# A change to a kernel

A Trainium2 kernel in raw Bass. Each change is traced through the code before it is run; then its result is given, and at the end why.

## The inputs

From the reference program:

~~~python
D_MODEL = 1024
BATCH = 1
SEQ = 512
DEPTH = 1
DEC_BATCH = 1
DEC_SEQ = 64
PAST_LEN = 512
CHUNK = 64
HEAD_DIM = 64
A_HEADS = 8
A_KV_HEADS = 2
A_GROUP = A_HEADS // A_KV_HEADS
WINDOW = 128
WIN_CHUNKS = WINDOW // CHUNK
B_HEADS = 4
D_FF = 2816
ROPE_THETA = 10000.0
RMS_EPS = 1e-6
Q_BLOCK = 128
A_Q_COLS = A_HEADS * HEAD_DIM
A_KV_COLS = A_KV_HEADS * HEAD_DIM
B_QK_COLS = 2 * B_HEADS * HEAD_DIM
B_V_COLS = B_HEADS * 2 * HEAD_DIM
IN_COLS = A_Q_COLS + 2 * A_KV_COLS + 2 * B_QK_COLS + B_V_COLS
MIX_WIDTH = A_Q_COLS + B_V_COLS
SCALE = HEAD_DIM ** -0.5
NEG = -1e30
kernel_name = "hybrid_swa_sink_diff_attn_macaron_step"
~~~

The reference program's inputs, by name, type and shape:

~~~text
x_prompt: float32 [1, 512, 1024]
x_sample: float32 [1, 64, 1024]
cache_a_k: float32 [1, 1, 128, 2, 64]
cache_a_v: float32 [1, 1, 128, 2, 64]
cache_b_k: float32 [1, 1, 512, 8, 64]
cache_b_v: float32 [1, 1, 512, 4, 128]
ffn1_norm: float32 [1, 1024]
ffn1_w_gate: float32 [1, 1024, 2816]
ffn1_w_up: float32 [1, 1024, 2816]
ffn1_w_down: float32 [1, 2816, 1024]
mix_norm: float32 [1, 1024]
w_in: float32 [1, 1024, 2304]
attn_sinks: float32 [1, 8]
lambda_q1: float32 [1, 64]
lambda_k1: float32 [1, 64]
lambda_q2: float32 [1, 64]
lambda_k2: float32 [1, 64]
subln_norm: float32 [1, 128]
w_out: float32 [1, 1024, 1024]
ffn2_norm: float32 [1, 1024]
ffn2_w_gate: float32 [1, 1024, 2816]
ffn2_w_up: float32 [1, 1024, 2816]
ffn2_w_down: float32 [1, 2816, 1024]
final_norm: float32 [1024]
~~~

## The kernel

This version passes the check below. Parts that the changes do not touch are left out, as marked.

~~~python
import concourse.bass as bass
import numpy as np
from concourse import mybir
from contextlib import ExitStack
FP32 = mybir.dt.float32
FP32R = mybir.dt.float32r
ALU = mybir.AluOpType
ACT = mybir.ActivationFunctionType
AX = mybir.AxisListType
P = 128
D_MODEL, D_FF = 1024, 2816
SEQ, DEC = 512, 64
TOK = SEQ + DEC
HALF = TOK // 2
HALF_TILES = -(-HALF // 128)
CHUNK, HEAD = 64, 64
PAST, A_PAST = 512, 128
# ... lines 18 to 21 left out
TAIL_FROM = 2 * PAIRED
TAIL = KF - TAIL_FROM
KH = KD // 2
PAIRS = 4
B_HEADS = 4
SEQ_TILES = SEQ // P
# ... lines 28 to 33 stand in the diff
RAW_WIDTH = 4608
PART = KH * P
PARTS = 7
H_TILES = PAIRED // 2 * PARTS // 2
X_AT = H_TILES - KD
EPS = 1e-6
NEG = -1e30
SCALE = HEAD ** -0.5
LAM_INIT = 0.2
BANK = 512
TILES = ["ka", "qa0", "qa1", "qa2", "qa3"] + [f"{n}b{h}" for h in range(B_HEADS) for n in "kq"]
# ... lines 45 to 66 left out
DOWN_SPLIT = 4
# ... lines 68 to 76 left out
    at = [0, 0, 0]
    run, landed = [None, 0, []], [0] * (RAW_SLOTS + BIG_SLOTS)
    def place(key, n_groups, n_units):
        kind = {"st": "big", "sd": "big", "dn": "dn"}.get(key[0], "small")
# ... lines 81 to 130 left out
B11, B21, B22, Q5, Q7, Q6, Q4 = 4, 5, 6, 0, 1, 2, 3
# ... lines 132 to 141 left out
    kind = key[0]
    if kind == "gu":
        return (SPLIT_LAST, SPLIT_Z, SPLIT_X)[(2 * key[2] + key[3]) % 3]
    if kind in ("oa", "ob") or kind == "qk" and key[1] >= FIRST_TILES:
# ... lines 146 to 148 left out
    kind = key[0]
    if kind == "gu":
        _, ffn, f, part = key
# ... lines 152 to 196 left out
        kind, t, _ = units[n]
# ... lines 198 to 209 left out
    for at, n in enumerate(scored):
        kind, head, i = units[n]
        parts = 2 if kind == "A" else 1
        for part in range(parts):
# ... lines 214 to 282 left out
    kind, _, i = UNITS[n]
    return kind[1:] == "s" or (kind == "A" and i == 1 and part == 1) or (kind == "B" and i == SEQ_TILES - 1)
def hybrid_step(nc, a, o):
    stack = ExitStack()
    with stack:
# ... lines 288 to 298 left out
        ident = sb("ident", [P, P])
        r_col = sb("r_col", [P, 2, 8])
# ... lines 301 to 320 left out
                    comb_flat[:, 4 * PART:4 * PART + (TAIL - DOWN_SPLIT) * P])
        with ExitStack() as att_mem:
            def am(name, shape, dt=FP32):
                return sb(name, shape, dt, att_mem)
            u_hi = am("u_hi", [P, KD, TOK], FP32R)
            u_lo = am("u_lo", [P, KD, TOK], FP32R)
# ... lines 327 to 333 stand in the diff
            q_a = am("q_a", [P, 2, SEQ])
            q_b = am("q_b", [P, 2, SEQ])
            probs_t = am("probs_t", [P, 2, BANK])
            o_b = am("o_b", [P, 2, TOK_TILES, P])
            neg_sink = am("neg_sink", [P, 20])
            sq_o = am("sq_o", [P, TOK_TILES, P])
# ... lines 340 to 346 stand in the diff
            st = am("st", [P, 2, 8, 4])
            ss_o = am("ss_o", [P, 7, 2, 8])
            inv_sum = am("inv_sum", [P, 2, TOK_TILES, 2])
            lam = am("lam", [P, 27])
            mix_lo = am("mix_lo", [P, KD, TOK], FP32R)
        turned, rope_x = ssq, sq
# ... lines 353 to 355 left out
        lvec = small[:, 21:21 + 4 * HEAD].rearrange("p (n d) -> p n d", n=4)
        acc = stack.enter_context(nc.psum_tensor("acc", [P, 8, BANK], FP32))
# ... lines 358 to 365 left out
        cache_in = sem("cache_in")
# ... lines 367 to 411 left out
        zeroed = sem("zeroed")
# ... lines 413 to 421 left out
        probs_t_ready = sem("probs_t_ready")
# ... lines 423 to 429 left out
        ob_turned = sem("ob_turned")
        mixhi_ready = sem("mixhi_ready")
        mix_ready = sem("mix_ready")
        kv_stored = sem("kv_stored")
        k_stored = [sem(f"k_stored{h}") for h in range(B_HEADS)]
# ... lines 435 to 444 left out
        T_BANK, O_BANK = 6, 7
        OUT_BANK = (2, 0, 4, 6, 0, 2, 4, 6)
        V_BANK = [2, 3, 0, 4, 5]
# ... lines 448 to 459 left out
        def width(p):
# ... lines 461 to 468 left out
        def raw_of(ffn, p):
            key, n = period_key(ffn, p), width(p)
# ... lines 471 to 473 left out
        def down_cols(t, d, part):
            first, last = ((0, DOWN_SPLIT), (DOWN_SPLIT, TAIL))[part]
            if d == KD - 2:
                return slots_of(t)[:, first:last, PART - P:PART]
            return t[:, first * P:last * P].rearrange("p (s n) -> p s n", n=P)
# ... lines 479 to 488 left out
        DOWN_BANK = (3, 7)
        def wait_up_free(engine, ffn, f):
            if f % 2:
                engine.wait_ge(h_ready, h_count(ffn, "B", f))
            else:
                engine.wait_ge(h_full, KF * ffn + f + 1)
        def part_cols(n):
            return slice(n * PART, (n + 1) * PART)
        def tile_bank(b):
            return T_BANK if b == 1 else 0
        def tile_users(b):
            name = TILES[b]
# ... lines 501 to 506 stand in the diff
        order_at = {n: i for i, n in enumerate(bank_order)}
        score_at = {n: i for i, n in enumerate(score_order)}
        probs_count = {n: i + 1 + sum(UNITS[x][0] == "A" for x in score_order[:i + 1]) for i, n in enumerate(score_order)}
        leaves = [ROUNDS[e[1]][0] for e in EVENTS if e[0] == "O" and leaves_after(*ROUNDS[e[1]])]
        pieces = [n for e, n in ((e[0], ROUNDS[e[1]][0] if e[0] == "O" else e[1]) for e in EVENTS
                                 if e[0] == "L" or e[0] == "O" and leaves_after(*ROUNDS[e[1]]))
                  if e == "L" or UNITS[n][0][0] == "A"]
        mix_count = {n: i + 1 for i, n in enumerate(pieces)}
        copy_count = {n: i + 1 for i, n in enumerate(n for n in leaves if UNITS[n][0][0] == "B")}
        def wait_outputs_left(pe, n):
            if UNITS[n][0][0] == "A":
# ... lines 518 to 533 left out
        def _(sp):
            def load_block(key, src, width):
                if ROOM[key]:
                    sp.wait_ge(split_ready, ROOM[key])
                sp.dma_start(raw[:, raw_at(key):raw_at(key) + width], src).then_inc(raw_in[LANDING[key][0]], 16)
# ... lines 539 to 549 left out
            def load_ffn(ffn):
# ... lines 551 to 558 left out
                for p in range(N_PERIODS):
# ... lines 560 to 563 left out
                    load_block(period_key(ffn, p), period_weights(ffn, p)[:, 0:3 * width(p)], 3 * width(p))
# ... lines 565 to 575 left out
            sp.dma_start(ident[:], a["ident"]).then_inc(ident_in, 16)
            load_ffn(0)
            def load_first(key):
                if key[0] == "v":
                    load_block(key, a["w_v"][key[1]], V_K * V_HALF)
# ... lines 581 to 585 left out
            sp.dma_start(trig[:], a["trig"]).then_inc(consts_in, 16)
            sp.dma_start(small[:], a["small"]).then_inc(consts_in, 16)
            for key in FIRST_BLOCKS[3:]:
                load_first(key)
            for b in range(len(TILES)):
                if b >= FIRST_TILES:
# ... lines 592 to 598 stand in the diff
                if b == 6:
                    sp.wait_ge(rope_done, 1)
                    sp.wait_ge(v_out, 2 * TOK_TILES)
# ... lines 602 to 612 stand in the diff
                    sp.dma_start(o["bk_p"][h], k_b[:, h % 2, :]).then_inc(k_stored[h], 16)
            for i in range(2 * KH):
                load_block((("oa", "ob")[i // KH], i % KH), a["w_out"][i], KD * P)
                if i == 2:
                    sp.wait_ge(rope_done, len(TILES))
                    h = B_HEADS - 1
# ... lines 619 to 621 left out
            for t in range(2):
                tok = slice(t * HALF, (t + 1) * HALF)
# ... lines 624 to 630 left out
            sp.wait_ge(kv_stored, KV_STORES)
            sp.wait_ge(bs_stored, 16)
            for h in range(B_HEADS):
                sp.wait_ge(k_stored[h], 16)
        @block.tensor
        def _(pe):
            def block_ready(key):
                pe.wait_ge(split_ready, GROUP[key] + 1)
            def feature_products(bank, base, k_in_block, hi, lo, k, first, last, token_halves=(0, 1)):
# ... lines 640 to 646 left out
            def token_sums(norm, bank):
                pe.wait_ge(ssq_added, KD * (norm + 1))
                for tt in range(TOK_TILES):
                    n_tok = P if tt < SEQ_TILES else DEC
# ... lines 651 to 696 left out
            def period_products(ffn, p):
                key = period_key(ffn, p)
                group, snaps = GROUP[key], 4 * (N_PERIODS * ffn + p)
                for n, (banks, c, slot) in enumerate(PRODUCTS):
# ... lines 701 to 704 left out
                    for k in range(k_tiles(p)):
                        if p == 0:
                            pe.wait_ge(c_ready, KH * ffn + k + 1)
                        elif key[0] == "sd" and key[3] == 0:
                            f = PAIRED * key[2] + 2 * k + 1
                            if f == KF - 1:
                                if n in (P1, P5):
                                    pe.wait_ge(h_ready, h_count(ffn, *(("E", f - 1) if n == P1 else ("A", f))))
                            elif n == P1:
                                pe.wait_ge(h_ready, max(h_count(ffn, "A", f), h_count(ffn, "B", f)))
# ... lines 715 to 735 left out
            def wait_down(ffn, d, k):
# ... lines 737 to 739 left out
                if d == KD - 2:
                    pe.wait_ge(h_ready, h_count(ffn, *(("A", KF - 5), ("A", KF - 5), ("A", KF - 3), ("A", KF - 3),
# ... lines 742 to 773 left out
            def final_sums(t):
# ... lines 775 to 778 left out
                for tt in range(HALF_TILES):
                    n_tok = min(P, HALF - tt * P)
# ... lines 781 to 797 left out
            def tile_step(b, k):
                if k == 0:
# ... lines 800 to 802 left out
                    elif b == 2:
                        pe.wait_ge(v_out, TOK_TILES + V_BANK.index(0) + 1)
# ... lines 805 to 821 left out
            for c in range(2):
                for kc in range(2):
                    key = ("v", 2 * c + kc)
                    block_ready(key)
                    for tt in range(TOK_TILES):
                        n_tok = P if tt < SEQ_TILES else DEC
                        if kc == 0:
                            if c == 1:
                                pe.wait_ge(v_out, tt + 1)
# ... lines 831 to 845 left out
            def scores(n):
# ... lines 847 to 851 left out
                if n == 0:
                    pe.wait_ge(v_out, 2 * TOK_TILES)
                if kind in ("As", "Bs"):
                    pe.wait_ge(cache_in, 64)
                if kind == "A":
                    for e in range(2):
                        rows = slice(HEAD * e, HEAD * e + HEAD)
                        for qi in range(2):
                            tile = 2 * i + qi
                            first = max(tile - 1, 0)
                            m = nc.tensor.matmul(
                                acc[:, bank + e, 256 * qi + (P if tile == 0 else 0):256 * (qi + 1)],
                                q_a[rows, t % 2, tile * P:(tile + 1) * P], k_a[rows, first * P:(tile + 1) * P],
                                start=True, stop=True)
                elif kind == "As":
                    m = nc.tensor.matmul(acc[:, bank, 0:A_PAST + DEC], q_diag[:, TILES.index(f"qa{t}") % 2, :],
                                         k_all_a[:], start=True, stop=True)
                elif kind == "B":
                    for e in range(2):
                        rows = slice(HEAD * e, HEAD * e + HEAD)
                        m = nc.tensor.matmul(acc[:, bank + e, 0:(i + 1) * P], q_b[rows, t % 2, i * P:(i + 1) * P],
                                             k_b[rows, t % 2, 0:(i + 1) * P], start=True, stop=True)
# ... lines 874 to 878 left out
            def transposes(r):
                n, part = ROUNDS[r]
                kind, t, i = UNITS[n]
                pe.wait_ge(probs_ready, probs_count[n] - (1 if kind == "A" and part == 0 else 0))
                if r == 0:
                    pe.wait_ge(x_out, 2)
                if r:
                    pe.wait_ge(probs_t_ready, r)
                pr = probs[:, score_at[n] % 2, :]
                if kind == "A":
                    for s in range(1 if i == 0 else 0, 4):
                        m = nc.tensor.transpose(acc[:, T_BANK, s * P:(s + 1) * P],
# ... lines 891 to 905 stand in the diff
                kind, t, i = UNITS[n]
                pe.wait_ge(probs_t_ready, r + 1)
                pt = probs_t[:, r % 2, :]
# ... lines 909 to 939 stand in the diff
                wait_scores_banks(pe, n)
                pe.wait_ge(ob_ready, h + 1)
# ... lines 942 to 949 stand in the diff
                if k % KH == 0:
                    if p or k:
                        pe.wait_ge(oa_added, 2 * p + k // KH)
                    else:
                        pe.wait_ge(x_out, len(TILES))
                if p == 0 and k < KH:
# ... lines 956 to 962 left out
            def ob_step(d, k):
                bank = OUT_BANK[d]
                if k == 0:
# ... lines 966 to 971 left out
                    elif d == 3:
                        pe.wait_ge(probs_t_ready, len(ROUNDS))
# ... lines 974 to 1009 left out
        def _(act):
            def hi_cols(cols, src, key, n_used):
# ... lines 1012 to 1014 left out
                nc.scalar.activation(cols, src, ACT.Copy).then_inc(hi_ready, 1)
            def hi_block(key):
                base, width = split_base(key), block_width(key)
# ... lines 1018 to 1022 left out
            def hi_loaded_sums(ffn, p):
# ... lines 1024 to 1026 left out
                nc.scalar.activation(parts_of(w_hi, P5, P7 - P5, p), loaded_of(ffn, p), ACT.Copy).then_inc(hi_ready, 1)
            def hi_sums(ffn, p):
                act.wait_ge(sum_ready, 2 * (N_PERIODS * ffn + p) + 2)
                act.wait_ge(block_used, former_used(ffn, p, P3))
                nc.scalar.activation(parts_of(w_hi, P6, P3 - P6, p), w_sum[:, :, 0:width(p)], ACT.Copy).then_inc(hi_ready, 1)
# ... lines 1032 to 1037 left out
            def hi_down(ffn, d, part):
                act.wait_ge(down_in, 32 * (2 * ffn + d - (KD - 2) + 1))
                act.wait_ge(block_used, UNIT[("st", ffn, KF - 1)] + ((DOWN_SPLIT, TAIL)[part] if d == KD - 2 else PARTS))
                nc.scalar.activation(down_cols(down_halves(d)[0], d, part), down_src(part), ACT.Copy).then_inc(hi_ready, 1)
# ... lines 1042 to 1045 left out
            def rms(norm, bank):
                act.wait_ge(sum_done, norm + 1)
                nc.scalar.activation(r_col[:, 0, 0:SEQ_TILES], acc[:, bank, 0:SEQ_TILES], ACT.Sqrt,
                                     scale=1.0 / D_MODEL, bias=eps[:, 0:1])
                nc.scalar.activation(r_col[0:DEC, 0, SEQ_TILES:TOK_TILES], acc[0:DEC, bank, SEQ_TILES:TOK_TILES],
                                     ACT.Sqrt, scale=1.0 / D_MODEL, bias=eps[0:DEC, 0:1]).then_inc(rms_done, 1)
            def row_of_roots(norm, bank):
                act.wait_ge(spread, norm + 1)
                nc.scalar.activation(rrow[:, :].rearrange("p (t n) -> p t n", t=2), acc[:, bank:bank + 2, 0:HALF],
                                     ACT.Copy).then_inc(r_ready, 1)
            def u_hi_part(norm, d):
                nc.scalar.activation((u_hi[:, d, :] if norm == 1 else h_hi[:, X_AT + d, :]), res[:, d, :], ACT.Copy,
                                     scale=gains[:, norm, d:d + 1]).then_inc(uhi_ready, 1)
# ... lines 1059 to 1073 left out
            def pair_hi_b(ffn_no, f):
# ... lines 1075 to 1080 left out
                nc.scalar.activation(pair_hi[:, at:at + 2, :], side[:, 6:8, :], ACT.Copy).then_inc(hhi_ready, 1)
            def pair_hi_a(ffn_no, f):
                act.wait_ge(q_ready, KF // 2 * ffn_no + f // 2 + 1)
                at, n = pair_slot(f, Q5), a_parts(f)
                nc.scalar.activation(pair_hi[:, at:at + n, :], side[:, 0:n, :], ACT.Copy).then_inc(hhi_ready, 1)
            def pair_hi_e(ffn_no, f):
                act.wait_ge(h_full, KF * ffn_no + f + 1)
                at = pair_slot(f, B11)
                nc.scalar.activation(pair_hi[:, at:at + 2, :], side[:, 4:6, :], ACT.Copy).then_inc(hhi_ready, 1)
            def comb_hi(ffn_no, j):
# ... lines 1091 to 1093 left out
                nc.scalar.activation(c_hi[:, j, 1:PARTS, :], b[:, 2:PARTS + 1, :], ACT.Copy).then_inc(chi_ready, 1)
            def plain_gate_up(ffn_no, f):
# ... lines 1096 to 1098 left out
                if f + 1 < PLAIN:
# ... lines 1100 to 1107 left out
                    if ffn_no and f == 0:
                        act.wait_ge(k_stored[B_HEADS - 1], 16)
# ... lines 1110 to 1123 left out
            def snap(to, ffn_no, p, n):
# ... lines 1125 to 1127 left out
                scale = (1.0 if key[0] == "st" else 0.5) * (-1.0 if n in (P5, P7) else 1.0)
                nc.scalar.activation(to, acc[:, PRODUCTS[n][0][side_of(p)], 0:HALF], ACT.Copy,
                                     scale=scale).then_inc(snapped, 1)
            def take_c21(ffn_no, p):
# ... lines 1132 to 1134 left out
                nc.scalar.activation(up[:, 0:HALF], acc[:, A_BANK[side_of(p)], 0:HALF], ACT.Copy,
                                     scale=-1.0).then_inc(c21_out, 1)
# ... lines 1137 to 1230 left out
            def next_square(ffn_no, i):
                norm = 2 * ffn_no + 1
                wait_finished(ffn_no, i)
                if i < 2:
                    act.wait_ge(h_ready, h_count(ffn_no, "A", KF - 1))
# ... lines 1236 to 1258 left out
            for c in range(2):
                for kc in range(2):
# ... lines 1261 to 1267 left out
                    if kc == 1:
                        for tt in range(TOK_TILES):
                            n_tok = P if tt < SEQ_TILES else DEC
                            if tt < TOK_TILES - 1:
                                act.wait_ge(v_done, (TOK_TILES - 1) * c + tt + 1)
                            else:
# ... lines 1274 to 1281 stand in the diff
                sl = score_at[n]
                par = sl % 2
                act.wait_ge(max_ready, sl + 1)
                if sl >= 2:
                    act.wait_ge(turned_done, last_round[score_order[sl - 2]] + 1)
                bank = pair(n)
                pr = probs[:, par, :]
                if kind == "A":
                    nc.scalar.activation(st[:, par, 3, :], st[:, par, 2, :], ACT.Exp)
                    for s in range(4):
                        m = nc.scalar.activation(pr[:, 256 * s:256 * (s + 1)],
                                                 acc[:, bank + s // 2, 256 * (s % 2):256 * (s % 2 + 1)], ACT.Exp,
                                                 scale=SCALE, bias=st[:, par, 1, s:s + 1],
                                                 accum_out=st[:, par, 4, s:s + 1])
                elif kind == "As":
                    nc.scalar.activation(st[:, par, 3, 0:1], st[:, par, 2, 0:1], ACT.Exp)
                    m = nc.scalar.activation(pr[:, 0:A_PAST + DEC], acc[:, bank, 0:A_PAST + DEC], ACT.Exp,
                                             scale=SCALE, bias=st[:, par, 1, 0:1], accum_out=st[:, par, 4, 0:1])
                elif kind == "B":
                    for e in range(2):
                        m = nc.scalar.activation(pr[:, BANK * e:BANK * e + (i + 1) * P], acc[:, bank + e, 0:(i + 1) * P],
                                                 ACT.Exp, scale=SCALE, bias=st[:, par, 1, e:e + 1],
                                                 accum_out=st[:, par, 4, e:e + 1])
                else:
                    m = nc.scalar.activation(pr[:, 0:TOK].rearrange("p (c n) -> p c n", c=2),
                                             acc[:, bank:bank + 2, 0:HALF], ACT.Exp,
                                             scale=SCALE, bias=st[:, par, 1, 0:1], accum_out=st[:, par, 4, 0:1])
                m.then_inc(exp_done, 1)
            def copy_turned(r):
                n, part = ROUNDS[r]
                kind, t, i = UNITS[n]
                act.wait_ge(turned_done, r + 1)
# ... lines 1314 to 1329 stand in the diff
                if not leaves_after(n, part):
                    return
                if kind[0] == "B":
                    act.wait_ge(o_done, r + 1)
                    if kind == "Bs":
                        if t >= 2:
                            act.wait_ge(ob_turned, t - 1)
                        nc.scalar.activation(o_b[0:DEC, t % 2, SEQ_TILES, :], acc[0:DEC, O_BANK, 0:P],
                                             ACT.Copy).then_inc(o_copied, 1)
                    else:
                        nc.scalar.activation(o_b[:, t % 2, 0:SEQ_TILES, :],
                                             acc[:, O_BANK, :].rearrange("p (t n) -> p t n", t=SEQ_TILES),
                                             ACT.Copy).then_inc(o_copied, 1)
# ... lines 1343 to 1345 left out
                    rows, tt = (slice(0, DEC), slice(SEQ_TILES, TOK_TILES)) if kind == "Bs" else \
                               (slice(0, P), slice(0, SEQ_TILES))
                    nc.scalar.activation(sq_o[rows, tt, :], o_b[rows, t % 2, tt, :],
                                         ACT.Square).then_inc(o_squared, 1)
            def root(n):
                h = UNITS[n][1]
                act.wait_ge(ss_ready, h + 1)
                nc.scalar.activation(ss_o[:, 3, h % 2, 0:TOK_TILES], ss_o[:, 0, h % 2, 0:TOK_TILES], ACT.Ln,
                                     scale=1.0 / P, bias=eps[:, 0:1]).then_inc(ss_log, 1)
                act.wait_ge(ss_log, h + 1)
                nc.scalar.activation(ss_o[:, 1, h % 2, 0:TOK_TILES], ss_o[:, 3, h % 2, 0:TOK_TILES], ACT.Exp,
                                     scale=-0.5).then_inc(ss_root, 1)
            def mix_hi_b(n):
                h = UNITS[n][1]
                act.wait_ge(ob_turned, h + 1)
# ... lines 1361 to 1363 left out
                nc.scalar.activation(mix_hi[:, PAIRS + h, SEQ:TOK], acc[:, bank + 1, 0:DEC], ACT.Copy,
                                     scale=lam[:, 6:7]).then_inc(mixhi_ready, 1)
# ... lines 1366 to 1378 left out
            act.wait_ge(kv_stored, KV_STORES)
# ... lines 1380 to 1384 left out
            for d in range(Y_GP):
                nc.scalar.activation((gate, up)[d][:], res[:, d, :], ACT.Copy,
                                     scale=gains[:, 3, d:d + 1]).then_inc(y_scaled, 1)
            for t in range(2):
# ... lines 1389 to 1395 left out
                nc.scalar.activation(r_col[:, 0, 0:full], acc[:, FINAL_BANK + t, 0:full], ACT.Sqrt,
                                     scale=1.0 / D_MODEL, bias=eps[:, 0:1])
                left = HALF - full * P
                nc.scalar.activation(r_col[0:left, 0, full:full + 1], acc[0:left, FINAL_BANK + t, full:full + 1],
                                     ACT.Sqrt, scale=1.0 / D_MODEL, bias=eps[0:left, 0:1]).then_inc(rms_done, 1)
                act.wait_ge(spread, 4 + 2 * t)
                nc.scalar.activation(rrow[:, tok], acc[:, COPY_BANK + t, 0:HALF], ACT.Copy).then_inc(final_r, 1)
        @block.vector
        def _(dve):
# ... lines 1405 to 1409 left out
            def lo_cols(cols, src, hi, group):
                dve.wait_ge(hi_ready, group + 1)
                return nc.vector.tensor_tensor(cols, src, hi.bitcast(FP32), ALU.subtract).then_inc(split_ready, 1)
            def lo_block(key):
                base, width = split_base(key), block_width(key)
# ... lines 1415 to 1425 left out
            def lo_a22(ffn, p):
                cols = slots_of(w_lo)[:, P4, 0:width(p)]
# ... lines 1428 to 1452 left out
            nc.vector.memset(r_col[:], 1.0).then_inc(set_up, 1)
# ... lines 1454 to 1481 left out
            def hidden(ffn_no, f):
# ... lines 1483 to 1486 left out
                to = up if f % 2 else h_even
                if f % 2 == 0 and f:
                    dve.wait_ge(h_ready, h_count(ffn_no, "A", f - 1))
                elif ffn_no and f == 0:
                    dve.wait_ge(h_ready, len(H_EVENTS))
                nc.vector.tensor_tensor(to, up, gate[:], ALU.mult).then_inc(h_full, 1)
# ... lines 1493 to 1501 left out
            def pair_lo_b(ffn_no, f):
                dve.wait_ge(hhi_ready, h_count(ffn_no, "B", f))
# ... lines 1504 to 1506 left out
            def pair_lo_a(ffn_no, f):
                dve.wait_ge(q_ready, KF // 2 * ffn_no + f // 2 + 1)
                dve.wait_ge(hhi_ready, h_count(ffn_no, "A", f))
# ... lines 1510 to 1541 left out
            def roots(norm):
                dve.wait_ge(rms_done, norm + 1)
                nc.vector.reciprocal(r_col[:, 1, 0:SEQ_TILES], r_col[:, 0, 0:SEQ_TILES]).then_inc(col_done, 1)
                nc.vector.reciprocal(r_col[0:DEC, 1, SEQ_TILES:TOK_TILES],
                                     r_col[0:DEC, 0, SEQ_TILES:TOK_TILES]).then_inc(col_done, 1)
                dve.wait_ge(ident_in, 16)
                dve.wait_ge(col_done, 2 * norm + 2)
                for tt in range(TOK_TILES):
                    n_tok = P if tt < SEQ_TILES else DEC
# ... lines 1551 to 1693 left out
            def down_out(ffn_no, d):
# ... lines 1695 to 1697 left out
                first, second = DOWN_BANK
# ... lines 1699 to 1736 left out
            for e in range(2):
                nc.vector.tensor_tensor_reduce(out=sq_o[:, e, 0:HEAD], in0=lvec[:, 2 * e, :],
                                               in1=lvec[:, 2 * e + 1, :], scale=1.0, scalar=0.0,
                                               op0=ALU.mult, op1=ALU.add,
                                               accum_out=lam[:, e:e + 1]).then_inc(lam_sums, 1)
            then(nc.vector.tensor_tensor(ident2[:], ident[:, 0:DEC], ident[:, DEC:2 * DEC], ALU.add))
            dve.wait_ge(lam_sums, 2)
            nc.vector.tensor_scalar(neg_sink[:], small[:, 0:20], -1.0, None, ALU.mult)
            nc.vector.memset(sq_o[:], 1.0)
            nc.vector.memset(inv_sum[:], 1.0)
            then(nc.vector.memset(o_b[:], 0.0))
            lo_block(two_on(("v", 2)))
            dve.wait_ge(lam_exp, 1)
            then(nc.vector.tensor_tensor(lam[:, 4:5], lam[:, 3:4], lam[:, 2:3], ALU.subtract))
            then(nc.vector.tensor_scalar(lam[:, 4:5], lam[:, 4:5], -LAM_INIT, None, ALU.add))
            nc.vector.memset(lam[0:HEAD, 5:6], 1.0)
            nc.vector.tensor_copy(lam[HEAD:P, 5:6], lam[HEAD:P, 4:5])
            then(nc.vector.tensor_scalar(lam[:, 6:7], gsub, 1.0 - LAM_INIT, None, ALU.mult))
            nc.vector.tensor_copy(lam[:, 7:8], lam[:, 6:7]).then_inc(coef_ready, 1)
            lo_block(two_on(("v", 3)))
            def maxima(n):
# ... lines 1758 to 1763 left out
                if kind == "A":
# ... lines 1765 to 1772 left out
                    cols, at = slice(0, 4), 4 * t
                elif kind == "As":
                    then(nc.vector.reduce_max(s[:, 0, 0:1], acc[:, bank, 0:A_PAST + DEC], AX.X))
                    cols, at = slice(0, 1), 16 + t
                elif kind == "B":
# ... lines 1778 to 1781 left out
                if kind[0] == "A":
                    width = cols.stop
# ... lines 1784 to 1787 left out
                else:
                    cols = slice(0, 2 if kind == "B" else 1)
                    nc.vector.tensor_scalar(s[:, 1, cols], s[:, 0, cols], -SCALE, None, ALU.mult).then_inc(max_ready, 1)
            def normalise(n):
# ... lines 1792 to 1795 left out
                pr = probs[:, par, :]
                dve.wait_ge(exp_done, sl + 1)
                cols = slice(0, {"A": 4, "As": 1, "B": 2, "Bs": 1}[kind])
# ... lines 1799 to 1822 left out
            def outputs(r):
# ... lines 1824 to 1831 left out
                if kind[0] == "A":
                    to = slice(SEQ, TOK) if sample else slice(0, SEQ)
# ... lines 1834 to 1837 left out
            def head_squares(n):
# ... lines 1839 to 1843 left out
                nc.vector.tensor_tensor(ss_o[:, 0, t % 2, 0:TOK_TILES], ss_o[:, 6, t % 2, 0:TOK_TILES],
                                        ss_o[:, 5, t % 2, 0:TOK_TILES], ALU.mult).then_inc(ss_ready, 1)
            def head_norm(n):
                h = UNITS[n][1]
                head_squares(n)
                total, first, root, square, half = (ss_o[:, c, h % 2, 0:TOK_TILES] for c in range(5))
# ... lines 1850 to 1896 left out
            dve.wait_ge(kv_stored, KV_STORES)
# ... lines 1898 to 1918 left out
            def last_roots(t):
# ... lines 1920 to 1922 left out
                nc.vector.reciprocal(r_col[:, 1, 0:full], r_col[:, 0, 0:full]).then_inc(col_done, 1)
                nc.vector.reciprocal(r_col[0:left, 1, full:full + 1], r_col[0:left, 0, full:full + 1]).then_inc(col_done, 1)
                dve.wait_ge(col_done, 2 * (4 + t))
                for tt in range(HALF_TILES):
                    n_tok = min(P, HALF - tt * P)
# ... lines 1928 to 1949 left out
        def _(gp):
            steps = [0]
            def then(ins):
                steps[0] += 1
                ins.then_inc(gp_step, 1)
                gp.wait_ge(gp_step, steps[0])
            def rotated(dst):
                for part in range(8):
                    cols = slice(part * SEQ // 8, (part + 1) * SEQ // 8)
                    m = nc.gpsimd.tensor_tensor(dst[:, cols], rope_x[:, cols], turned[:, cols], ALU.add)
                return m
            def clear_sums(norm):
                nc.gpsimd.memset(ssq[:], 0.0).then_inc(ssq_zero, 1)
                gp.wait_ge(ssq_zero, norm)
            def sums(norm):
                gp.wait_ge(sum_done, SUMS_BEFORE[norm])
                if norm != 2:
                    gp.wait_ge(h_ready, h_count(norm // 2, "A", KF - 1))
                clear_sums(norm)
                for d in range(KD - 1 if norm == 3 else KD):
                    gp.wait_ge(sq_ready, KD * norm + d + 1)
                    gp.wait_ge(ssq_added, KD * norm + d)
                    square = h_even if norm != 2 and d % 2 else sq
                    nc.gpsimd.tensor_tensor(ssq[:], ssq[:], square, ALU.add).then_inc(ssq_added, 1)
            def add_weights(ffn):
                for p in range(N_PERIODS):
                    key = period_key(ffn, p)
                    slot, count = LANDING[key]
                    gp.wait_ge(parts_in[slot - RAW_SLOTS], count)
                    n = 2 * width(p)
                    nc.gpsimd.dma_start(loaded_sums[slot - RAW_SLOTS][:, 0:n], period_weights(ffn, p)[:, 0:n],
                                        accum_op=ALU.add).then_inc(raw_sum[slot - RAW_SLOTS], 16)
            add_weights(0)
            sums(1)
            gp.wait_ge(block_used, FFN1_UNITS)
            nc.gpsimd.memset(q_diag[:], 0.0).then_inc(zeroed, 1)
            gp.wait_ge(r_ready, 2)
# ... lines 1987 to 1994 stand in the diff
                    cols = slice(part * TOK // 6, (part + 1) * TOK // 6)
                    steps[0] += 1
                    nc.gpsimd.tensor_tensor(turned[:, cols], turned[:, cols], trig[:, 1, cols],
                                            ALU.mult).then_inc(gp_step, 1)
                gp.wait_ge(gp_step, steps[0])
                gp.wait_ge(x_out, b + 1)
                if name == "ka":
                    rotated(k_a)
                    m = nc.gpsimd.tensor_tensor(k_all_a[:, A_PAST:A_PAST + DEC], rope_x[:, SEQ:TOK],
                                                turned[:, SEQ:TOK], ALU.add)
                else:
# ... lines 2006 to 2008 left out
                    if former:
                        gp.wait_ge(scores_done, max(score_at[n] for n in former) + 1)
                    if name[0] == "k":
                        if int(name[2]) >= 2:
                            gp.wait_ge(k_stored[int(name[2]) - 2], 16)
# ... lines 2014 to 2016 left out
                    else:
# ... lines 2018 to 2021 left out
                        if before:
                            gp.wait_ge(scores_done, max(score_at[n] for n in before) + 1)
                        for e in range(2):
                            rows = slice(HEAD * e, HEAD * e + HEAD)
                            m = nc.gpsimd.tensor_tensor(q_diag[rows, b % 2, rows], rope_x[rows, SEQ:TOK],
# ... lines 2027 to 2030 left out
                gp.wait_ge(rope_done, b + 1)
# ... lines 2032 to 2034 left out
            gp.wait_ge(y_scaled, Y_GP)
            for part in range(2):
                gp.wait_ge(final_r, part + 1)
# ... lines 2038 to 2052 left out
def kernel(**inputs):
# ... lines 2054 to 2091 left out
    rows = np.concatenate([np.r_[t * HEAD:(t + 1) * HEAD, (t + PAIRS) * HEAD:(t + PAIRS + 1) * HEAD]
# ... lines 2093 to 2147 left out
~~~

## The check

Each version is built for the chip and then run in the instruction-level simulator with its race detector on. The run must end, and the outputs must be finite and agree with the reference within bounds. A version can fail by a data race, a semaphore race, a deadlock, NaN or inf, wrong values, a read of memory that it has not written, or a refusal by the build. The simulator fills memory that was never written with NaN and refuses most reads of bytes that still belong to an earlier tile. The race detector takes semaphore waits and drains, with what follows from them, as order. Queue order serves between TensorE's matmuls and transposes, except in the row-tile case below; on another engine it does not order a compute instruction's write after an earlier compute instruction's read, whatever the distance. It also counts as data races, when nothing orders them, two engines on one PSUM bank and 32-partition quadrant, reads included; two matmuls from different row tiles of one tiling mode into one bank and quadrant; and two Pool instructions in which different Q7 cores both read or both write the same 16 partitions, the cores being counted from each operand's start partition. A wait on an engine's compute instruction covers its earlier compute instructions. Most reads of SBUF or PSUM bytes last written under another tensor's name are refused, padding included.

## Change 1, to the kernel above

~~~diff
--- before.py
+++ after.py
@@ -28,6 +28,8 @@
 TOK_TILES = SEQ_TILES + 1
 V_COLS = 640
 V_HALF = V_COLS // 2
+V_B = 3 * HEAD
+V_WIDTH = V_B + B_HEADS * P
 V_K = KD // 2
 RAW_SLOTS, BIG_SLOTS = 3, 2
 RAW_SMALL, RAW_BIG = 1280, 1536
@@ -327,7 +329,7 @@
             mix_hi = am("mix_hi", [P, KD, TOK], FP32R)
             k_all_b = am("k_all_b", [P, B_HEADS, PAST + DEC])
             k_b = am("k_b", [P, 2, SEQ])
-            v_new = am("v_new", [P, TOK_TILES, V_COLS])
+            v_new = am("v_new", [P, TOK_TILES, V_WIDTH])
             v_past_b = am("v_past_b", [P, SEQ_TILES, BANK])
             probs = am("probs", [P, 2, 2 * BANK])
             trig = am("trig", [P, 2, TOK])
@@ -340,7 +342,7 @@
             k_a = am("k_a", [P, SEQ])
             q_diag = am("q_diag", [P, 2, P])
             k_all_a = am("k_all_a", [P, A_PAST + DEC])
-            v_past_a = am("v_past_a", [P, P])
+            v_past_a = am("v_past_a", [P, 4 * HEAD])
             small = am("small", [P, 16 + 4 + 1 + 4 * HEAD])
             ident2 = am("ident2", [P, DEC])
             diag = am("diag", [P, DEC])
@@ -501,6 +503,14 @@
             return [n for n, u in enumerate(UNITS) if u[0] != "L" and (
                 name == "ka" and u[0][0] == "A" or name == f"qa{u[1]}" and u[0][0] == "A"
                 or name[1] == "b" and int(name[2]) == u[1] and u[0][0] == "B")]
+        def two_heads(t):
+            return t.rearrange("p (e n) -> p e n", e=2)[:, :, 0:HEAD]
+        def by_head(t):
+            return t.rearrange("p (e n) -> p e n", e=2)
+        def one_head(e):
+            return slice(HEAD * e, HEAD * e + P)
+        def b_values(t):
+            return slice(V_B + P * t, V_B + P * (t + 1))
         score_order = [n for e, n, *_ in EVENTS if e == "S"]
         l_order = [n for e, n, *_ in EVENTS if e == "L"]
         bank_order = [n for e, n, *_ in EVENTS if e in "SL"]
@@ -592,7 +602,7 @@
                     load_first(("qk", b))
                 if b == 0:
                     sp.dma_start(k_all_a[:, 0:A_PAST], a["k_past_a"]).then_inc(cache_in, 16)
-                    sp.dma_start(v_past_a[:], a["v_past_a"]).then_inc(cache_in, 16)
+                    sp.dma_start(two_heads(v_past_a[:]), by_head(a["v_past_a"])).then_inc(cache_in, 16)
                 if b == 1:
                     sp.dma_start(k_all_b[:, :, 0:PAST], a["k_past_b"]).then_inc(cache_in, 16)
                     sp.dma_start(v_past_b[:], a["v_past_b"]).then_inc(cache_in, 16)
@@ -602,11 +612,11 @@
                     sp.dma_start(o["ak_p"], k_a[:, SEQ - A_PAST:SEQ]).then_inc(kv_stored, 16)
                     sp.wait_ge(cache_in, 64)
                     sp.dma_start(o["ak_s"], k_all_a[:, DEC:A_PAST + DEC]).then_inc(kv_stored, 16)
-                    sp.dma_start(o["av_p"], v_new[:, SEQ_TILES - 1, 0:P]).then_inc(kv_stored, 16)
-                    sp.dma_start(o["av_s"][0:DEC, :], v_past_a[DEC:A_PAST, :]).then_inc(kv_stored, 16)
-                    sp.dma_start(o["av_s"][DEC:A_PAST, :], v_new[0:DEC, SEQ_TILES, 0:P]).then_inc(kv_stored, 16)
-                    sp.dma_start(o["bv_p"], v_new[:, 0:SEQ_TILES, P:V_COLS]).then_inc(kv_stored, 16)
-                    sp.dma_start(o["bv_s"], v_new[0:DEC, SEQ_TILES, P:V_COLS]).then_inc(kv_stored, 16)
+                    sp.dma_start(by_head(o["av_p"]), two_heads(v_new[:, SEQ_TILES - 1, 0:4 * HEAD])).then_inc(kv_stored, 16)
+                    sp.dma_start(by_head(o["av_s"][0:DEC, :]), two_heads(v_past_a[DEC:A_PAST, :])).then_inc(kv_stored, 16)
+                    sp.dma_start(by_head(o["av_s"][DEC:A_PAST, :]), two_heads(v_new[0:DEC, SEQ_TILES, 0:4 * HEAD])).then_inc(kv_stored, 16)
+                    sp.dma_start(o["bv_p"], v_new[:, 0:SEQ_TILES, V_B:V_WIDTH]).then_inc(kv_stored, 16)
+                    sp.dma_start(o["bv_s"], v_new[0:DEC, SEQ_TILES, V_B:V_WIDTH]).then_inc(kv_stored, 16)
                 if b >= 8 and b % 2 == 0:
                     h = (b - 8) // 2
                     sp.wait_ge(rope_done, TILES.index(f"kb{h}") + 1)
@@ -891,15 +901,14 @@
                                                 pr[:, BANK * part + s * P:BANK * part + (s + 1) * P], ident[:])
                 elif kind == "As":
                     nc.tensor.transpose(acc[:, T_BANK, 0:P], pr[:, 0:P], ident[:])
-                    m = nc.tensor.transpose(acc[0:DEC, T_BANK, P:2 * P], pr[:, P:P + DEC], ident[:])
+                    m = nc.tensor.transpose(acc[:, T_BANK, P:2 * P], pr[:, P:2 * P], ident[:])
                 elif kind == "B":
                     for j in range(i + 1):
                         m = nc.tensor.transpose(acc[:, T_BANK, j * P:(j + 1) * P], pr[:, j * P:(j + 1) * P], ident[:])
                 else:
                     for j in range(TOK_TILES):
-                        rows = P if j < SEQ_TILES else DEC
-                        m = nc.tensor.matmul(acc[0:rows, T_BANK, j * DEC:(j + 1) * DEC],
-                                             pr[:, j * P:j * P + rows], diag[:], start=True, stop=True)
+                        m = nc.tensor.matmul(acc[:, T_BANK, j * DEC:(j + 1) * DEC],
+                                             pr[:, j * P:(j + 1) * P], diag[:], start=True, stop=True)
                 m.then_inc(turned_done, 1)
             def values(r):
                 n, part = ROUNDS[r]
@@ -909,31 +918,30 @@
                 if r and leaves_after(*ROUNDS[r - 1]):
                     wait_outputs_left(pe, ROUNDS[r - 1][0])
                 if kind == "A":
-                    rows = slice(HEAD * part, HEAD * part + HEAD)
                     for qi in range(2):
                         tile = 2 * i + qi
                         for s in range(1 if tile == 0 else 0, 2):
-                            m = nc.tensor.matmul(acc[rows, O_BANK, tile * P:(tile + 1) * P],
-                                                 v_new[:, tile - 1 + s, HEAD * part:HEAD * part + HEAD],
+                            m = nc.tensor.matmul(acc[:, O_BANK, tile * P:(tile + 1) * P],
+                                                 v_new[:, tile - 1 + s, one_head(part)],
                                                  pt[:, (2 * qi + s) * P:(2 * qi + s + 1) * P],
-                                                 start=s == (tile == 0), stop=s == 1)
+                                                 start=tile == 0 and part == 0, stop=s == 1 and part == 1,
+                                                 skip_group_check=True)
                 elif kind == "As":
                     for e in range(2):
-                        rows = slice(HEAD * e, HEAD * e + HEAD)
-                        nc.tensor.matmul(acc[rows, O_BANK, 0:DEC], v_past_a[:, rows], pt[:, e * DEC:(e + 1) * DEC],
-                                         start=True, stop=False)
-                        m = nc.tensor.matmul(acc[rows, O_BANK, 0:DEC], v_new[0:DEC, SEQ_TILES, rows],
-                                             pt[0:DEC, P + e * DEC:P + (e + 1) * DEC], start=False, stop=True)
+                        nc.tensor.matmul(acc[:, O_BANK, 0:DEC], v_past_a[:, one_head(e)], pt[:, e * DEC:(e + 1) * DEC],
+                                         start=e == 0, stop=False)
+                        m = nc.tensor.matmul(acc[:, O_BANK, 0:DEC], v_new[:, SEQ_TILES, one_head(e)],
+                                             pt[:, P + e * DEC:P + (e + 1) * DEC], start=False, stop=e == 1)
                 elif kind == "B":
                     for j in range(i + 1):
                         m = nc.tensor.matmul(acc[:, O_BANK, i * P:(i + 1) * P], pt[:, j * P:(j + 1) * P],
-                                             v_new[:, j, P * (t + 1):P * (t + 2)], start=j == 0, stop=j == i)
+                                             v_new[:, j, b_values(t)], start=j == 0, stop=j == i)
                 else:
                     for j in range(SEQ_TILES):
-                        nc.tensor.matmul(acc[0:DEC, O_BANK, 0:P], pt[:, j * DEC:(j + 1) * DEC],
+                        nc.tensor.matmul(acc[:, O_BANK, 0:P], pt[:, j * DEC:j * DEC + P],
                                          v_past_b[:, j, P * t:P * (t + 1)], start=j == 0, stop=False)
-                    m = nc.tensor.matmul(acc[0:DEC, O_BANK, 0:P], pt[0:DEC, SEQ_TILES * DEC:TOK_TILES * DEC],
-                                         v_new[0:DEC, SEQ_TILES, P * (t + 1):P * (t + 2)], start=False, stop=True)
+                    m = nc.tensor.matmul(acc[:, O_BANK, 0:P], pt[:, SEQ_TILES * DEC:SEQ_TILES * DEC + P],
+                                         v_new[:, SEQ_TILES, b_values(t)], start=False, stop=True)
                 m.then_inc(o_done, 1)
             def heads_back(n):
                 h = UNITS[n][1]
@@ -942,8 +950,7 @@
                 bank = pair(n)
                 for tt in range(SEQ_TILES):
                     nc.tensor.transpose(acc[:, bank, tt * P:(tt + 1) * P], o_b[:, h % 2, tt, :], ident[:])
-                nc.tensor.transpose(acc[:, bank + 1, 0:DEC], o_b[0:DEC, h % 2, SEQ_TILES, :],
-                                    ident[0:DEC, 0:DEC]).then_inc(ob_turned, 1)
+                nc.tensor.transpose(acc[:, bank + 1, 0:P], o_b[:, h % 2, SEQ_TILES, :], ident[:]).then_inc(ob_turned, 1)
             def oa_step(p, k):
                 if k == 0:
                     block_ready(("oa", p))
@@ -1274,8 +1281,12 @@
                                 hi_block(two_on(key))
                                 act.wait_ge(block_used, UNIT[key] + 1)
                             act.wait_ge(col_done, 4)
-                            nc.scalar.activation(v_new[0:n_tok, tt, c * V_HALF:(c + 1) * V_HALF],
-                                                 acc[0:n_tok, V_BANK[tt], 0:V_HALF], ACT.Copy,
+                            if c == 0:
+                                nc.scalar.activation(v_new[0:n_tok, tt, 0:HEAD], acc[0:n_tok, V_BANK[tt], 0:HEAD],
+                                                     ACT.Copy, scale=r_col[0:n_tok, 1, tt:tt + 1])
+                            first, to = (0, HEAD + V_HALF) if c else (HEAD, 2 * HEAD)
+                            nc.scalar.activation(v_new[0:n_tok, tt, to:to + V_HALF - first],
+                                                 acc[0:n_tok, V_BANK[tt], first:V_HALF], ACT.Copy,
                                                  scale=r_col[0:n_tok, 1, tt:tt + 1]).then_inc(v_out, 1)
             def exps(n):
                 kind, t, i = UNITS[n]
@@ -1314,16 +1325,9 @@
                 if r >= 2:
                     act.wait_ge(o_done, r - 1)
                 pt = probs_t[:, r % 2, :]
-                if kind == "As":
-                    nc.scalar.activation(pt[:, 0:P], acc[:, T_BANK, 0:P], ACT.Copy)
-                    m = nc.scalar.activation(pt[0:DEC, P:2 * P], acc[0:DEC, T_BANK, P:2 * P], ACT.Copy)
-                elif kind == "Bs":
-                    nc.scalar.activation(pt[:, 0:4 * DEC], acc[:, T_BANK, 0:4 * DEC], ACT.Copy)
-                    m = nc.scalar.activation(pt[0:DEC, 4 * DEC:5 * DEC], acc[0:DEC, T_BANK, 4 * DEC:5 * DEC], ACT.Copy)
-                else:
-                    cols = slice(P if kind == "A" and i == 0 else 0, BANK if kind == "A" else (i + 1) * P)
-                    m = nc.scalar.activation(pt[:, cols], acc[:, T_BANK, cols], ACT.Copy)
-                m.then_inc(probs_t_ready, 1)
+                width = {"A": BANK, "As": 2 * P, "B": (i + 1) * P, "Bs": TOK_TILES * DEC}[kind]
+                cols = slice(P if kind == "A" and i == 0 else 0, width)
+                nc.scalar.activation(pt[:, cols], acc[:, T_BANK, cols], ACT.Copy).then_inc(probs_t_ready, 1)
             def outputs(r):
                 n, part = ROUNDS[r]
                 kind, t, i = UNITS[n]
@@ -1987,8 +1991,12 @@
             gp.wait_ge(consts_in, 32)
             for c in range(2):
                 nc.gpsimd.tensor_tensor(trig[:, c, :], trig[:, c, :], rrow[:], ALU.mult).then_inc(trig_ready, 1)
+            nc.gpsimd.memset(v_new[:, :, HEAD:2 * HEAD], 0.0).then_inc(zeroed, 1)
+            nc.gpsimd.memset(v_new[DEC:P, SEQ_TILES, 0:HEAD], 0.0).then_inc(zeroed, 1)
+            nc.gpsimd.memset(v_new[DEC:P, SEQ_TILES, 2 * HEAD:V_WIDTH], 0.0).then_inc(zeroed, 1)
+            nc.gpsimd.memset(v_past_a[:, HEAD:2 * HEAD], 0.0).then_inc(zeroed, 1)
             gp.wait_ge(trig_ready, 2)
-            gp.wait_ge(zeroed, 1)
+            gp.wait_ge(zeroed, 5)
             for b, name in enumerate(TILES):
                 gp.wait_ge(turn_done, b + 1)
                 for part in range(6):
~~~

### Trace

1. The diff, hunk by hunk.
- Constants: `V_B` = 192, `V_WIDTH` = 192 + 512 = 704.
- `v_new` grows from [128, 5, 640] to [128, 5, 704]; `v_past_a` from [128, 128] to [128, 256].
- Helpers: `two_heads`, `by_head`, `one_head(e)` = 0:128 or 64:192, `b_values(t)` = 192+128t : 320+128t.
- SP: the `v_past_a` load (`cache_in`) and five stores (`kv_stored`) get new views.
- PE `transposes`: "As" and "Bs" widen to 128 columns of `pr` and 128 partitions of bank 6.
- PE `values`: all outputs take 128 partitions of bank 7; new start flags for "A" and "As".
- `heads_back`: full 128×128 transpose of `o_b` tile 4.
- ScalarE: `v_new` written in the new layout; `copy_turned` becomes one copy.
- GpSimd: four memsets, `zeroed` wait 1 to 5.

2. Layout of `v_new`. For c = 0 the first copy fills 0:64; `first, to` = (64, 128) fills 128:384 from PSUM 64:320. For c = 1, (0, 384) fills 384:704. Old column x ≥ 64 moves to x + 64, so old 128(t+1) becomes 192 + 128t, which is `b_values(t)`. `two_heads` of 0:256 picks 0:64 and 128:192, both heads. `v_out` still rises once per (c, tt), on the later copy, which covers the earlier one. In `v_past_a` the load fills 0:64 and 128:192, the memset 64:128; 192:256 stays unwritten and no view reads it. Semaphore counts of the DMAs are unchanged. The two tensors grow by 5×64×4 + 128×4 = 1792 bytes per partition; the total cannot be formed.

3. Start flags of "A". `one_head(0)` is [head 0 | zeros], `one_head(1)` is [zeros | head 1], so the parts add into disjoint row halves. Only tile 0, part 0 has `start`. The Trainium skill, PSUM — Partial Sum Buffer, states that such a matmul clears the written-bits of the whole bank on the quadrants written, and that later ones overwrite where the bit is clear and add where it is set. Unit i = 0, part 0: tile 0 starts, tile 1 s = 0 overwrites 128:256, s = 1 adds. Part 1 adds to both. Unit i = 1: tiles 2 and 3 overwrite, then add. This holds if no other unit writes bank 7 between i = 0 and i = 1; `leaves_after` empties "A" only at i = 1, part 1, which fits. The order of `ROUNDS` is left out. "As" starts at e = 0 and stops at e = 1, one ordinary group.

4. The four memsets: order among themselves. `v_new[:, :, 64:128]` covers 128 partitions from 0. The next two cover partitions 64:128, columns 0:64 and 128:704 of tile 4. The bytes are disjoint, but the check counts two Pool instructions in which different Q7 cores write the same 16 partitions, "the cores being counted from each operand's start partition". First memset: partitions 64–79 fall to core 4, up to 112–127 on core 7. Second memset: start partition 64, so partitions 64–79 fall to core 0, up to 112–127 on core 3. Is there a wait between them? Each has only `.then_inc(zeroed, 1)`; the first waits are `gp.wait_ge(trig_ready, 2)` and `gp.wait_ge(zeroed, 5)` after all four. The Trainium skill, GPSIMD Engine Reference, warns that consecutive Pool instructions are no barrier between cores: each starts the next instruction once its own share is done. So memset 1 (cores 4–7) and memset 2 (cores 0–3) write partitions 64–127 unordered.

5. The same pairing recurs. The two `trig` multiplies just before write all partitions from 0 and are waited on only after the memsets. Memset 4 on `v_past_a` starts at partition 0 and follows memset 3 with no wait. Does the passing code hold such a pair? Its printed `q_diag[rows, b % 2, rows]` loop has e = 0 on partitions 0:64 and e = 1 on 64:128, which share no 16 partitions; the `then` or wait around it is partly left out. It gives no counter-example. By the check's wording, the pair in step 4 is a data race, met on every schedule, before the rope loop begins.

6. Memsets against other engines. They follow `gp.wait_ge(block_used, FFN1_UNITS)`, as the `q_diag` memset does; what earlier occupied those bytes is left out. ScalarE writes `v_new[0:n_tok, tt, ...]` at 0:64 and 128:704, with rows 0:64 for tile 4: disjoint from the zeroed bytes. The `v_past_a` DMA is disjoint from 64:128. TensorE's reads come after `rope_done`, which follows `zeroed` ≥ 5; the wait in `scores` is left out. `zeroed` is waited at its full count of 5, so no other subset of increments meets it.

7. Widened reads of `probs`. "As" writes `pr[:, 0:192]` and the transpose now reads 128:256. "Bs" writes `pr[:, 0:576]` and j = 4 reads 512:640. The extra 64 columns hold whatever an earlier unit of the same parity wrote; an "A" unit writes all 1024. They become partitions 64:128 of `pt` and meet the zeroed rows of `v_new` tile 4, giving finite × 0. No memset of `probs` is added, so a sample unit that comes first on its parity would read unwritten bytes, and NaN × 0 would be NaN. The order of `EVENTS` is left out. The earlier writer of that parity is covered through `probs_ready`.

8. Widened reads of `probs_t`. "Bs" copies 0:320; the last matmul reads 256:384 as the stationary operand, so 320:384 is stale from an earlier round. These columns feed only output partitions 64:128 of bank 7, and `outputs` copies `acc[0:DEC, O_BANK, 0:P]`. Values are safe; that the bytes were written depends again on round order, an "A" round with width 512 having filled them.

9. `copy_turned`. "As" width 256 and "Bs" width 320 are now written on all 128 partitions of bank 6 by the widened transposes. The removed branches held no waits, and `probs_t_ready` still rises once a round.

10. `heads_back`. It reads rows 64:128 of `o_b` tile 4, set by `nc.vector.memset(o_b[:], 0.0)`; the lines of `head_norm` that may rescale them are left out. Of bank + 1, `mix_hi_b` reads only `acc[:, bank + 1, 0:DEC]`. Bank + 1 was already guarded by `wait_scores_banks`. The operand is a legal 128×128 fp32 tile.

11. Weighing. Layout, flags and counts agree. Steps 7 and 8 leave possible unwritten reads that rest on unseen order and come later, in attention. The Pool pair of steps 4 and 5 is certain on every schedule and comes first: the memset starting at partition 64 beside Pool writes starting at partition 0, with no wait between. The forecast is a data race.

Verdict before the run: it fails with a data race (chance of passing: 17 in 100).

### Result

The version failed with a data race.

~~~text
RaceCondition: Serialization hazard (Pool instruction with Q7 core 4 writing SBUF partitions 64-79 then Pool instruction with Q7 core 0 writing SBUF partitions 64-79): the earlier instruction is Pool instruction #46 and engine Pool is only synchronized with Pool instructions through #42 when the current instruction issues; two Q7 cores both reading, or both writing, the same 16 SBUF partitions at the same time can corrupt data and hang the Pool engine (seen on trn2 hardware). Make the Pool engine wait for the earlier instruction's completion before it issues the current one.
Earlier instruction:
I-14179 :  PL Memset out=[dt.float32@v_new_set+64:[[3520, 128], [704, 5], [1, 64]]] mode=Const constant=0  update:S[zeroed]++1
Current instruction:
I-14180 :  PL Memset out=[dt.float32@v_new_set+228096:[[3520, 64], [1, 64]]] mode=Const constant=0  update:S[zeroed]++1
~~~

## Trying a fix

Step 4 found it: #46 is the `v_new[:, :, HEAD:2 * HEAD]` memset (core 4 on partitions 64-79), and the current one starts at partition 64 (core 0). Pool is synchronized only through #42. Step 5's return to partition 0 in the `v_past_a` memset needs the same cure.

~~~diff
--- before.py
+++ after.py
@@ -1993,7 +1993,8 @@
                 nc.gpsimd.tensor_tensor(trig[:, c, :], trig[:, c, :], rrow[:], ALU.mult).then_inc(trig_ready, 1)
             nc.gpsimd.memset(v_new[:, :, HEAD:2 * HEAD], 0.0).then_inc(zeroed, 1)
+            nc.gpsimd.memset(v_past_a[:, HEAD:2 * HEAD], 0.0).then_inc(zeroed, 1)
+            gp.wait_ge(zeroed, 3)
             nc.gpsimd.memset(v_new[DEC:P, SEQ_TILES, 0:HEAD], 0.0).then_inc(zeroed, 1)
             nc.gpsimd.memset(v_new[DEC:P, SEQ_TILES, 2 * HEAD:V_WIDTH], 0.0).then_inc(zeroed, 1)
-            nc.gpsimd.memset(v_past_a[:, HEAD:2 * HEAD], 0.0).then_inc(zeroed, 1)
             gp.wait_ge(trig_ready, 2)
             gp.wait_ge(zeroed, 5)
~~~

All writes from partition 0 now precede `gp.wait_ge(zeroed, 3)`, which counts the `q_diag` memset and two more and also covers the `trig` multiplies. The two memsets from partition 64 share one core mapping, and the existing wait for 5 closes them before the rope loop. The count stays 5 and no space is added. The remaining risk is a hidden unwritten read of `probs` or `probs_t` in the widened sample units, which depends on unprinted order; passing is somewhat likelier. Chance of passing: 69 in 100.

The patched version passed the check.

The pass confirms the cause: the Pool writes are ordered where the start partition changes, and with all four memsets kept this cures the fault. "All writes from partition 0 now precede" the wait is too wide: the rope loop writes from partition 0 later, behind `gp.wait_ge(zeroed, 5)`. No run tested the `v_past_a` move alone, and the patched version was not run on a chip.

## Why change 1 failed

The deciding rule comes from the check: two Q7 cores must not write the same 16 partitions unordered, even at disjoint bytes. Before the change, the printed Pool writes here, the `q_diag` memset and the `trig` multiplies, all started at partition 0, and waits on `trig_ready` and `zeroed` closed them before the rope loop. The message reports corruption and hangs on trn2; a chip run was not made.

The trace in hindsight. Steps 4 and 5 decided it, and they hold. Steps 3, 7 and 8 rested on the left-out order of `ROUNDS` and `EVENTS`, and steps 6 and 10 on left-out waits and `head_norm` lines. The patched version keeps the start flags, the widened reads of `probs` and `probs_t`, the full `o_b` transpose and the memsets on GpSimd, so these doubts close for the check. The further Pool pairs of step 5, memset 3 with memset 4 and the `trig` multiplies with memsets 2 and 3, went unreported. In the patched version the `v_past_a` memset and the multiplies are complete before the first memset from partition 64 issues.

To carry over. When a change adds or moves a GpSimd instruction, compare it with every GpSimd instruction, adjacent or not, that no completion wait or explicit drain separates from it. Where both read or both write common partitions from operands with different start partitions, count the Q7 cores from each start partition; if the same 16 partitions fall to different cores, a completion wait or an explicit drain is needed between the two instructions. Disjoint bytes and a wait after the whole group do not satisfy the check.
